# A change to a kernel

A Trainium2 kernel in raw Bass. Each change is traced through the code before it is run; then its result is given, and at the end why.

## The inputs

From the reference program:

~~~python
D_MODEL = 1024
BATCH = 1
SEQ = 256
DEPTH = 2
CHUNK = 64
N_META = 16
Q_BLOCK = 128
EPS = 1e-6
ROPE_THETA = 10000.0
RET_HEADS = 4
RET_QK_DIM = 128
RET_V_DIM = 128
RET_QK_W = RET_HEADS * RET_QK_DIM
RET_WIDTH = RET_HEADS * RET_V_DIM
MLA_HEADS = 4
MLA_NOPE = 128
MLA_ROPE = 64
MLA_V = 128
MLA_Q_RANK = 256
MLA_KV_RANK = 128
MLA_WIDTH = MLA_HEADS * MLA_V
MIX_WIDTH = RET_WIDTH + MLA_WIDTH
IN_SIZES = (RET_QK_W, RET_QK_W, RET_WIDTH, RET_WIDTH, MLA_Q_RANK, MLA_KV_RANK, MLA_ROPE)
D_IN = sum(IN_SIZES)
IN_SPLITS = tuple(int(s) for s in np.cumsum(IN_SIZES)[:-1])
D_FF = 3584
N_EXPERTS = 8
TOP_K = 2
N_DENSE = (DEPTH + 1) // 2
N_MOE = DEPTH // 2
kernel_name = "hybrid_retention_mla_moe_chunk_causal"
_drawn_inputs = setup_inputs
def setup_inputs(seed: int = 0) -> dict:
    key = jax.random.key(seed)
    ks = jax.random.split(key, 24)
    f32 = jnp.float32
    def nrm(k, shape, fan_in):
        return jax.random.normal(k, shape, f32) * (fan_in ** -0.5)
    def gain(k, shape):
        return 1.0 + 0.02 * jax.random.normal(k, shape, f32)
    return {
        "x": jax.random.normal(ks[0], (BATCH, SEQ, D_MODEL), f32),
        "meta_tokens": jax.random.normal(ks[1], (N_META, D_MODEL), f32),
        "attn_norm": gain(ks[2], (DEPTH, D_MODEL)),
        "w_in": nrm(ks[3], (DEPTH, D_MODEL, D_IN), D_MODEL),
        "q_norm": gain(ks[4], (DEPTH, MLA_Q_RANK)),
        "w_uq": nrm(ks[5], (DEPTH, MLA_Q_RANK, MLA_HEADS * (MLA_NOPE + MLA_ROPE)), MLA_Q_RANK),
        "kv_norm": gain(ks[6], (DEPTH, MLA_KV_RANK)),
        "w_ukv": nrm(ks[7], (DEPTH, MLA_KV_RANK, MLA_HEADS * (MLA_NOPE + MLA_V)), MLA_KV_RANK),
        "ret_out_gain": gain(ks[8], (DEPTH, RET_WIDTH)),
        "mla_out_gain": gain(ks[9], (DEPTH, MLA_WIDTH)),
        "w_out": nrm(ks[10], (DEPTH, MIX_WIDTH, D_MODEL), MIX_WIDTH),
        "ffn_norm": gain(ks[11], (DEPTH, D_MODEL)),
        "dense_w_gate": nrm(ks[12], (N_DENSE, D_MODEL, D_FF), D_MODEL),
        "dense_w_up": nrm(ks[13], (N_DENSE, D_MODEL, D_FF), D_MODEL),
        "dense_w_down": nrm(ks[14], (N_DENSE, D_FF, D_MODEL), D_FF),
        "router_w": nrm(ks[15], (N_MOE, D_MODEL, N_EXPERTS), D_MODEL),
        "moe_w_gate": nrm(ks[16], (N_MOE, N_EXPERTS, D_MODEL, D_FF), D_MODEL),
        "moe_w_up": nrm(ks[17], (N_MOE, N_EXPERTS, D_MODEL, D_FF), D_MODEL),
        "moe_w_down": nrm(ks[18], (N_MOE, N_EXPERTS, D_FF, D_MODEL), D_FF),
        "final_norm": gain(ks[19], (D_MODEL,)),
    }
def setup_inputs(seed=0):
    import zlib
    import numpy as np
    out = dict(_drawn_inputs(seed))
    spreads = {}
    factors = {'ret_out_gain': 4.641, 'final_norm': 8.163, 'q_norm': 3.572, 'ffn_norm': 3.396}
    for name, (base, spread) in spreads.items():
        noise = np.random.default_rng([zlib.crc32(name.encode()), seed]).standard_normal(out[name].shape)
        drawn = base * np.exp(spread * noise) if base else spread * noise
        out[name] = __import__('jax').numpy.asarray(drawn.astype(out[name].dtype))
    for name, factor in factors.items():
        out[name] = (out[name] * factor).astype(out[name].dtype)
    return out
~~~

## The kernel

This version passes the check below. Parts that the changes do not touch are left out, as marked.

~~~python
from contextlib import ExitStack
import numpy as np
import concourse.bass as bass
from concourse import mybir
F32 = mybir.dt.float32
F32R = mybir.dt.float32r
I32 = mybir.dt.int32
ALU = mybir.AluOpType
ACT = mybir.ActivationFunctionType
AX = mybir.AxisListType
P = 128
D = 1024
DK = D // P
# ... lines 14 to 20 left out
ROPE = 64
SCALE = (P + ROPE) ** -0.5
DFF = 3584
EXPERTS = 8
CAP = 128
BIG = 1e30
SCRATCH = 13632
GAIN_AT = 10144
UNIT = 2048
# ... lines 30 to 36 stand in the diff
ATTN_UNITS = 18
CHUNKS = DFF // 256
FFN_UNITS = 3 * CHUNKS
DENSE_AT = ATTN_UNITS
ATTN1_AT = ATTN_UNITS + FFN_UNITS
MOE_AT = 2 * ATTN_UNITS + FFN_UNITS
N_UNITS = MOE_AT + EXPERTS * FFN_UNITS
MOE_CHUNKS = DFF // 512
ROUNDS = FRAMES // CAP
# ... lines 46 to 50 left out
C_ID = 4 * L
C_TRI, C_IOTA = C_ID + P, C_ID + 2 * P
C_LOW = C_IOTA + CAP
# ... lines 54 to 56 left out
TILES = [(META, P), (META + P, P), (0, META)]
# ... lines 58 to 79 left out
MOE_ORDER = moe_order()
def is_direct(n):
    return (n - (ATTN1_AT if n >= ATTN1_AT else 0)) in DIRECT
SPLIT_OF = {}
# ... lines 84 to 87 left out
MOE_SPLIT = len(SPLIT_OF)
UNIT_OF = {v: k for k, v in SPLIT_OF.items()} | {MOE_SPLIT + n: MOE_AT + n for n in range(AHEAD)}
def build(nc, stream, h0, gains, router_w, fnorm, consts, out):
    with ExitStack() as ctx:
        def sb(name, shape, dt=F32):
            return ctx.enter_context(nc.sbuf_tensor(name, shape, dt))
        def sem(name):
            return ctx.enter_context(nc.semaphore(name))
# ... lines 96 to 98 left out
        hT = sb("hT", [P, DK, L])
        sq = sb("sq", [P, 8 * L])
# ... lines 101 to 109 left out
        x_hi = parts[:, 0:DK * CAP].rearrange("p (k c) -> p k c", k=DK)
        x_lo = parts[:, DK * CAP:2 * DK * CAP].rearrange("p (k c) -> p k c", k=DK)
# ... lines 112 to 118 left out
        rw_gain = sb("rw_gain", [P, DK, EXPERTS])
        ones = sb("ones", [P, P])[:, :]
        warm = sb("warm", [P, 1])
        eps_sb = sb("eps_sb", [P, 1])
# ... lines 123 to 154 left out
        acc = carve3(2, D)
        hn_tok = carve3(2, D)
        sil_moe, a_moe = carve(512), carve(512)
        ye = carve(D)
        G, G_last = carve3(2, CAP), carve3(2, CAP)
        graded = carve(512)
        route = carve3(EXPERTS, 2)
        nxt = carve(2)
        far = carve3(2, EXPERTS)
        logit, sel, gate = carve3(2, EXPERTS), carve3(2, EXPERTS), carve3(2, EXPERTS)
# ... lines 165 to 170 left out
        res = carve3(2, D)
        dev_tok = carve3(2, 4)
        assert at[0] <= GAIN_AT
        gain_row = scratch[:, GAIN_AT:GAIN_AT + D]
# ... lines 175 to 180 left out
        bank = [ctx.enter_context(nc.psum_tensor(f"bank{i}", [P, 512], F32)) for i in range(8)]
        slot_in = [sem(f"slot_in{i}") for i in range(MOE_SLOTS)]
        direct_used, split_hi, split_lo, w_used = sem("direct_used"), sem("split_hi"), sem("split_lo"), sem("w_used")
        af_ready, mixf_ready, mix_hi = sem("af_ready"), sem("mixf_ready"), sem("mix_hi")
        first_in, first_hi, first_lo = sem("first_in"), sem("first_hi"), sem("first_lo")
        row_hi, row_ready, sq_summed, mla_read = sem("row_hi"), sem("row_ready"), sem("sq_summed"), sem("mla_read")
        eps_ready, mean_ready, mean_rooted = sem("eps_ready"), sem("mean_ready"), sem("mean_rooted")
        g_done, g_scaled, rg_scaled = sem("g_done"), sem("g_scaled"), sem("rg_scaled")
        a_hi_ready = sem("a_hi_ready")
        const_in, fn_in, out_stored = sem("const_in"), sem("fn_in"), sem("out_stored")
# ... lines 191 to 197 stand in the diff
        rot_ready, rope_done = sem("rot_ready"), sem("rope_done")
        c_ready = sem("c_ready")
        sc_done, sc_free, p1_ready, exp_done, p2_ready = (
            sem("sc_done"), sem("sc_free"), sem("p1_ready"), sem("exp_done"), sem("p2_ready"))
        pt_done, pt_free, rs_done, decayed = sem("pt_done"), sem("pt_free"), sem("rs_done"), sem("decayed")
        silu_g, mix_ready, wo_done = sem("silu_g"), sem("mix_ready"), sem("wo_done")
        gu_done, silu_done, a_ready, d_done = sem("gu_done"), sem("silu_done"), sem("a_ready"), sem("d_done")
        link_sem = sem("vector_link")
        lg_done, sel_ready, pos_done = sem("lg_done"), sem("sel_ready"), sem("pos_done")
        gexp_in, gexp_out = sem("gexp_in"), sem("gexp_out")
# ... lines 208 to 214 stand in the diff
        table_set, table_out, slot_ready, pair_ready, slot_out, table_in = (
            sem("table_set"), sem("table_out"), sem("slot_ready"), sem("pair_ready"), sem("slot_out"), sem("table_in"))
        gates_ready, hn_out, rows_in, rows_set = sem("gates_ready"), sem("hn_out"), sem("rows_in"), sem("rows_set")
        acc_out, acc_in = sem("acc_out"), sem("acc_in")
        e_link = sem("expert_link")
        fsq, fstd, res_ready = sem("final_squares"), sem("final_std"), sem("res_ready")
        y_hi_ready, y_lo_ready, fin_eps, fin_scale = sem("y_hi_ready"), sem("y_lo_ready"), sem("fin_eps"), sem("fin_scale")
        graded_ready, last_half = sem("graded_ready"), sem("last_half")
        y_half = sem("y_half")
        def col(c, n=P):
            return c_sb[:, c:c + n]
# ... lines 226 to 260 left out
        def _(sp):
# ... lines 262 to 270 left out
            def load_rows(q):
                sp.dma_start(hT[:, 2 * q:2 * q + 2, :], h0[:, 2 * q:2 * q + 2, :]).then_inc(x_in[q], 16)
# ... lines 273 to 285 left out
            for n in range(3, MOE_AT):
                b = n - ATTN1_AT if n >= ATTN1_AT else n
                load(n, used_cols.get(b, UNIT) if b < ATTN_UNITS else UNIT)
                if n == ATTN1_AT + U_T2:
                    sp.wait_ge(rope_done, 2 * N_ROPES)
                    sp.dma_start(gain_row, fnorm[:, 1, :]).then_inc(gain_in, 16)
            def load_round(r):
                with sp.Fori(0, EXPERTS) as e:
                    it = r * EXPERTS + e
                    for m in range(FFN_UNITS):
                        if m == SLOTS:
                            sp.wait_ge(tok_free, 4)
                        before = SLOTS if 2 <= m < SLOTS else MOE_SLOTS
                        sp.wait_ge(split_lo, it * FFN_UNITS + (MOE_SPLIT + m - before + 1))
# ... lines 300 to 310 left out
            sp.dma_start(out[0:P, :], res[:, 0, :]).then_inc(out_stored, 16)
            sp.wait_ge(res_ready, 2)
            sp.dma_start(out[P:2 * P, 0:512], res[:, 1, 0:512]).then_inc(out_stored, 16)
            sp.wait_ge(last_half, 1)
            sp.dma_start(out[P:2 * P, 512:D], res[:, 1, 512:D]).then_inc(out_stored, 16)
            sp.wait_ge(out_stored, 48)
        @block.gpsimd
        def _(pool):
            nc.gpsimd.memset(ones, 1.0).then_inc(ones_set, 1)
            nc.gpsimd.memset(eps_sb[:], EPS).then_inc(ones_set, 1)
# ... lines 321 to 325 left out
            nc.gpsimd.tensor_tensor(rw_gain[:, :, :], rw_sb[:, :, :], g, ALU.mult).then_inc(rw_ready, 1)
# ... lines 327 to 333 left out
            pool.dma_start(slots, slot_sb[:, :, :]).then_inc(table_out, 16)
            pool.wait_ge(const_in, 16)
            pool.dma_start(acc_rows[FRAMES:FRAMES + CAP, :], c_sb[:, 0:D]).then_inc(acc_out, 16)
            pool.wait_ge(gain_in, 16)
# ... lines 338 to 344 stand in the diff
            pool.wait_ge(pair_ready, 1)
            for n in range(4):
                pool.indirect_dma_start(
                    out=slot_rows, out_offset=bass.IndirectOffsetOnAxis(ap=tok_slot[:, n:n + 1], axis=0),
# ... lines 349 to 354 left out
            pool.dma_start(acc_rows[0:FRAMES, :].rearrange("(t p) d -> p t d", t=2), acc[:, :, :]).then_inc(acc_out, 16)
# ... lines 356 to 366 left out
            def passes(first):
                for n in range(first, first + EXPERTS):
                    pool.wait_ge(gt_done, 2 * n + 2)
# ... lines 370 to 373 left out
            def take_back(count):
                pool.wait_ge(acc_out, 32 + 16 * (count - 1))
                pool.dma_start(acc[:, :, :], acc_rows[0:FRAMES, :].rearrange("(t p) d -> p t d", t=2)).then_inc(acc_in, 16)
# ... lines 377 to 385 left out
        def _(pe):
# ... lines 387 to 393 left out
            def mm(dst, lhsT, rhs, start, stop, inc=None):
                return release(nc.tensor.matmul(dst, lhsT, rhs, start=start, stop=stop), inc)
            def turn(dst, src, inc=None):
                n = src.shape[0]
                return release(nc.tensor.transpose(dst, src, ident[0:n, 0:n]), inc)
# ... lines 399 to 402 left out
            def keep_clock(count, b=6):
                for _ in range(count):
                    mm(bank[b][:, 0:P], ones, ones, True, True)
# ... lines 406 to 408 left out
            def attention(layer):
# ... lines 410 to 453 left out
                def tok_rows(src, t):
                    p0, n = TILES[t]
# ... lines 456 to 520 left out
                def spread(name):
                    odd, h = name[1] == "R", int(name[2])
                    dst = rot_bank(name)
                    pe.wait_ge(pack_ready, 2 * layer + odd + 1)
# ... lines 525 to 554 left out
                for t in range(3):
                    p0, rows = TILES[t]
# ... lines 557 to 596 left out
                p0 = f0
# ... lines 598 to 608 left out
                for d in range(6):
                    wo(d, retained, True)
                if layer == 0:
                    wo(6, latent, False)
                    wo(7, latent, False)
# ... lines 614 to 640 stand in the diff
                    for j, kind in enumerate("gu"):
                        w = [x.rearrange("p (k c) -> p k c", k=DK) for x in split(pe, DENSE_AT + FFN_POS[kind, c])]
                        first = c == 0 and j == 0
                        if c:
                            pe.wait_ge(af_ready if j else g_scaled, c)
                        else:
                            pe.wait_ge(h_added, 8 if j else 6)
                        for k0, k1 in GROUPS if first else [(0, DK)]:
                            if first:
                                pe.wait_ge(row_ready, DK + k1)
# ... lines 651 to 658 left out
                def down(c):
# ... lines 660 to 663 left out
                    for d in range(DK):
                        if c or d >= 4:
                            pe.wait_ge(h_added, 8 + c * DK + d - 3)
# ... lines 667 to 674 left out
                down(CHUNKS - 1)
            def routing():
                pe.wait_ge(sel_ready, 1)
                pe.wait_ge(h_added, 16 + DK * CHUNKS)
                b = bank[2]
                mm(b[:, 0:8], tri, sel[:, 0, :], True, True)
                mm(b[:, 8:16], ones, sel[:, 0, :], True, False)
                mm(b[:, 8:16], tri, sel[:, 1, :], False, True)
# ... lines 683 to 696 stand in the diff
                    turn(bank[7 - d // 4][:, (d % 4) * CAP:(d % 4 + 1) * CAP], x_rows[:, d * P:(d + 1) * P],
                         gt_done if d % 4 == 3 else None)
            def turn_last():
# ... lines 700 to 706 stand in the diff
                    for t in range(2):
                        pe.wait_ge(y_hi_ready, half + 1)
                        mm(bank[2 * half + t][:, :], into_tokens[:, t * P:(t + 1) * P], y_hi[:, c], True, False)
                        pe.wait_ge(y_lo_ready, half + 1)
                        mm(bank[2 * half + t][:, :], into_tokens[:, t * P:(t + 1) * P], y_lo[:, c], False, True, sc_out)
            def expert(it, last=False):
                def ready(key):
                    m = MOE_SPLIT + MOE_ORDER.index(key)
                    pe.wait_ge(split_lo, it * FFN_UNITS + (m + 1))
                    return w_hi[:, m % HSLOTS, :], w_lo[:, m % HSLOTS, :]
# ... lines 717 to 722 stand in the diff
                            end = k == DK - 1
                            mm3(dst[:, :], [x_hi[:, k, :], x_lo[:, k, :]], [x[:, kk, :] for x in w], k == 0, end,
                                e_gu if end and kind == "u" else None)
                        used_up.append((w_used, 1))
                def turn_hidden(c):
                    pe.wait_ge(e_af, it * MOE_CHUNKS + c + 1)
                    for f in range(4):
                        turn(bank[6 if c < MOE_CHUNKS - 1 else 3][:, f * CAP:(f + 1) * CAP], a_moe[:, f * P:(f + 1) * P],
                             at_done if f == 3 else None)
                def down(c):
                    for i in range(2):
# ... lines 734 to 738 left out
                        if i == 0:
                            pe.wait_ge(e_a, it * MOE_CHUNKS + c + 1)
# ... lines 741 to 749 left out
                def down_by_halves():
                    c = MOE_CHUNKS - 1
                    w = [None, None]
                    pe.wait_ge(e_a, it * MOE_CHUNKS + c + 1)
                    for half in range(2):
                        for f in range(4):
                            i = f // 2
                            if half == 0 and f % 2 == 0:
                                w[i] = [x.rearrange("p (f n) -> p f n", f=2) for x in ready(("d", c, i))]
# ... lines 759 to 765 stand in the diff
                    into("g", c)
                    turn_hidden(c - 1)
                    into("u", c)
                    down(c - 1)
# ... lines 770 to 773 left out
                assert not used_up
            pe.wait_ge(ones_set, 4)
            keep_clock(24)
            attention(0)
# ... lines 778 to 786 stand in the diff
                expert(it)
            expert(last, last=True)
            scatter_last()
        @block.scalar
        def _(act):
            A = nc.scalar.activation
            def high(n):
                arrived(act, UNIT_OF[n])
                if n >= HSLOTS:
                    act.wait_ge(w_used, n - HSLOTS + 1)
                A(w_hi[:, n % HSLOTS, :], slot(UNIT_OF[n]), ACT.Copy).then_inc(split_hi, 1)
            def high_half(j):
                act.wait_ge(slot_in[0] if j else first_in, 16)
                c = slice(j * UNIT // 2, (j + 1) * UNIT // 2)
                A(w_hi[:, 0, c], ring[:, 0, c], ACT.Copy).then_inc(split_hi if j else first_hi, 1)
            def row_high(n, k):
                if n:
                    act.wait_ge(h_added, [0, 0, 8 + DK * (CHUNKS - 1)][n] + k + 1)
# ... lines 805 to 808 left out
                A(row(n, k)[0], hT[:, k, :], ACT.Copy, scale=row_gain(n, k)).then_inc(row_hi, 1)
            def row_square(k):
                A(sq3[:, k, :], hT[:, k, :], ACT.Square).then_inc(sq_ready, 1)
            def row_root(n):
                act.wait_ge(ms_done, n + 1)
                A(std[:, 3, :], norm_bank(n)[:, 0:L], ACT.Sqrt, bias=eps_sb[:, 0:1], scale=1.0 / D).then_inc(std_ready, 1)
# ... lines 815 to 829 left out
            def attention(layer):
# ... lines 831 to 836 left out
                def keep(name, dst, rows=P, cols=L):
                    A(dst[:, first_of(name, layer):], src(name, rows, cols), ACT.Copy).then_inc(out_free, 1)
                def keep_square(name, dst, sq_dst):
                    s = src(name)
                    A(dst[:, first_of(name, layer):], s, ACT.Copy)
                    A(sq_dst[:, first_of(name, layer):], s, ACT.Square).then_inc(out_free, 1)
                def mean(name, dst, n):
                    A(dst, src(name), ACT.Copy, scale=1.0 / n).then_inc(out_free, 1)
                def root(name, dst, n):
                    A(dst[:, first_of(name, layer):], src(name), ACT.Sqrt, bias=eps_sb[:, 0:1], scale=1.0 / n).then_inc(out_free, 1)
                def keep_raw(name):
# ... lines 848 to 851 left out
                    half = ROPE // 2 if "pe" in name else P // 2
# ... lines 853 to 865 left out
                def tables(h):
# ... lines 867 to 869 left out
                    A(STy[0:META, h % 2, f0:L], y[0:META, f0:L], ACT.Copy).then_inc(pt_free, 1)
# ... lines 871 to 875 left out
                A(std[:, 2, :], std[:, 3, :], ACT.Square, scale=EPS ** 0.5).then_inc(eps_ready, 1)
# ... lines 877 to 883 left out
                for name in ROPES[2:9]:
                    keep_raw(name)
                    if name == "q1":
                        act.wait_ge(mean_ready, layer + 1)
                        A(std[:, 0:2, :], std[:, 0:2, :], ACT.Sqrt).then_inc(mean_rooted, 1)
# ... lines 889 to 909 left out
                for name in OUTS[OUTS.index("g0"):]:
# ... lines 911 to 930 left out
                    elif name == "bM3":
                        act.wait_ge(mixf_ready, 5 * layer + 1)
                        A(mla_parts[layer][0][:, :, f0:L], qn[:, :, f0:L], ACT.Copy).then_inc(mix_hi, 1)
# ... lines 934 to 937 left out
                for h in range(HEADS):
                    act.wait_ge(mixf_ready, 5 * layer + 2 + h)
                    A(ret_parts[layer][0][:, h, f0:L], qT[:, h, f0:L], ACT.Copy).then_inc(mix_hi, 1)
            def dense():
                for m, (kind, c) in enumerate(FFN_ORDER):
                    n = SPLIT_OF[DENSE_AT] + m + HSLOTS
                    if kind == "u":
                        act.wait_ge(af_ready, c + 1)
                        A(ad_hi[c % 2], a_dense, ACT.Copy).then_inc(a_hi_ready, 1)
                    if m < FFN_UNITS - 1:
                        high(n)
                    if kind == "g":
                        act.wait_ge(g_scaled, c + 1)
                        A(sil_dense, sil_dense, ACT.Silu).then_inc(silu_done, 1)
# ... lines 952 to 962 stand in the diff
                    copy(n)
                A(warm[:, :], eps_sb[:, :], ACT.Sqrt)
                square(2)
                square(3)
                act.wait_ge(tok_sum, 1)
                A(dev_tok[:, :, 2:3], dev_tok[:, :, 2:3], ACT.Sqrt, bias=eps_sb[:, 0:1], scale=1.0 / D).then_inc(tok_std, 1)
                copy(2)
                copy(3)
            def scatter_copy(it):
                act.wait_ge(w_used, it * FFN_UNITS + MOE_SPLIT)
# ... lines 973 to 980 stand in the diff
                def high_of(m):
                    n = MOE_SPLIT + m
                    act.wait_ge(slot_in[m % MOE_SLOTS], it * (16 * FFN_UNITS // MOE_SLOTS) + moe_arrivals(m))
                    act.wait_ge(w_used, it * FFN_UNITS + (n - HSLOTS + 1))
                    A(w_hi[:, n % HSLOTS, :], moe_slot(m), ACT.Copy).then_inc(split_hi, 1)
                def hidden(c):
# ... lines 987 to 994 stand in the diff
                    last = (kind, c, i) == ("d", MOE_CHUNKS - 2, 0)
                    if last:
                        hidden(c + 1)
                    if not final or m + HSLOTS < FFN_UNITS:
                        high_of(m + HSLOTS)
                    if (kind, i) == ("g", 1) and c:
                        hidden(c - 1)
                    if last and not final:
                        take(it + 1)
# ... lines 1004 to 1014 left out
            high(2)
# ... lines 1016 to 1018 left out
            row_root(1)
            high(n + 2)
            dense()
            rows(2)
# ... lines 1023 to 1036 stand in the diff
                expert(it)
            expert(last, final=True)
            for half in range(2):
                act.wait_ge(y_half, half + 1)
                A(y_hi[:, half * 512:(half + 1) * 512], bank[4 + half][:, :], ACT.Copy,
                  scale=slot_gate[:, last + 1, :]).then_inc(y_hi_ready, 1)
                if half == 0:
                    A(warm[:, :], eps_sb[:, :], ACT.Sqrt)
            def square(n):
                half, t = n // 2, n % 2
                c = slice(half * 512, (half + 1) * 512)
                act.wait_ge(acc_added, n + 1)
                A(res[:, t, c], acc[:, t, c], ACT.Square, scale=D ** -0.5, accum_out=fin[:, t, half:half + 1]).then_inc(fsq, 1)
            square(0)
            square(1)
            for t in range(2):
# ... lines 1053 to 1055 left out
                A(fin[:, t, 3:4], fin[:, t, 1:2], ACT.Sqrt, bias=fin[:, t, 2:3]).then_inc(fstd, 1)
            act.wait_ge(graded_ready, 1)
            act.wait_ge(fin_scale, 2)
            A(res[:, 1, 512:D], graded, ACT.Copy, scale=fin[:, 1, 3:4]).then_inc(last_half, 1)
        @block.vector
        def _(dve):
            V = nc.vector
            chain = [0]
            def link(ins, inc=None):
                if inc is not None:
                    ins.then_inc(inc, 1)
                    dve.wait_ge(inc, 1)
                    return
                chain[0] += 1
                ins.then_inc(link_sem, 1)
                dve.wait_ge(link_sem, chain[0])
            def low(n):
                dve.wait_ge(split_hi, n + 1)
                V.tensor_tensor(w_lo[:, n % HSLOTS, :], slot(UNIT_OF[n]), w_hi[:, n % HSLOTS, :].bitcast(F32),
                                ALU.subtract).then_inc(split_lo, 1)
            def low_half(j):
                dve.wait_ge(split_hi if j else first_hi, 1)
                c = slice(j * UNIT // 2, (j + 1) * UNIT // 2)
                V.tensor_tensor(w_lo[:, 0, c], ring[:, 0, c], w_hi[:, 0, c].bitcast(F32),
                                ALU.subtract).then_inc(split_lo if j else first_lo, 1)
            def row_low(n, k):
                dve.wait_ge(row_hi, n * DK + k + 1)
                high_part, low_part = row(n, k)
                V.scalar_tensor_tensor(out=low_part, in0=hT[:, k, :], scalar=row_gain(n, k), in1=high_part.bitcast(F32),
                                       op0=ALU.mult, op1=ALU.subtract).then_inc(row_ready, 1)
# ... lines 1086 to 1093 left out
            def attention(layer):
# ... lines 1095 to 1097 left out
                def rope(r):
# ... lines 1099 to 1109 left out
                    V.tensor_tensor(dst, raw[:, r % 3, c], cos, ALU.mult).then_inc(link_sem, 1)
# ... lines 1111 to 1113 left out
                    V.tensor_tensor(rot[:, c], turned[:, r % 3, c], sin, ALU.mult).then_inc(rot_ready, 1)
                    dve.wait_ge(link_sem, chain[0])
                    dve.wait_ge(rot_ready, layer * N_ROPES + r + 1)
                    if name == "kpe":
                        link(V.tensor_tensor(dst, dst, rot[:, c], ALU.add))
                        V.tensor_tensor(dst, dst, r_row[:, :], ALU.mult).then_inc(rope_done, 1)
# ... lines 1120 to 1147 left out
                def decay(h):
# ... lines 1149 to 1152 left out
                    V.tensor_tensor(STy[0:META, s, f0:L], bank[5 + 2 * s][0:META, f0:L], t2[0:META, h * L + f0:(h + 1) * L],
                                    ALU.mult).then_inc(decayed, 1)
                def rest(j):
# ... lines 1156 to 1160 left out
                    V.tensor_tensor(dst, full, high_part.bitcast(F32), ALU.subtract).then_inc(mix_ready, 1)
# ... lines 1162 to 1171 left out
                V.tensor_tensor(std[:, 0:2, :], std[:, 0:2, :], std[:, 2:3, :].to_broadcast([P, 2, L]), ALU.add).then_inc(mean_ready, 1)
# ... lines 1173 to 1203 left out
                V.reciprocal(sq3[:, 0, f0:L], sq3[:, 0, f0:L]).then_inc(pack_ready, 1)
# ... lines 1205 to 1207 left out
                V.tensor_tensor(rg[:, 0:3, f0:L], rg[:, 0:3, f0:L], r_row[:, f0:L].unsqueeze(1).to_broadcast([P, 3, L - f0]),
                                ALU.mult).then_inc(rg_scaled, 1)
# ... lines 1210 to 1217 left out
                V.tensor_tensor(rg[:, 3, f0:L], rg[:, 3, f0:L], r_row[:, f0:L], ALU.mult).then_inc(rg_scaled, 1)
                dve.wait_ge(out_free, o_("sR", layer) + 1)
                V.reciprocal(sq3[:, 2, f0:L], sq3[:, 2, f0:L]).then_inc(pack_ready, 1)
# ... lines 1221 to 1227 left out
                for h in range(HEADS):
                    dve.wait_ge(out_free, o_(f"bR{h}", layer) + 1)
                    V.tensor_tensor(qT[:, h, f0:L], qT[:, h, f0:L], std[:, h, f0:L], ALU.mult).then_inc(mixf_ready, 1)
# ... lines 1231 to 1233 left out
                p0 = f0
                for d in range(DK):
                    if layer == 0 and d == 6:
                        row_low(1, 3)
                        row_low(1, 4)
                    dve.wait_ge(wo_done, DK * layer + d + 1)
                    V.tensor_tensor(hT[:, d, p0:L], hT[:, d, p0:L], bank[(d + 4) % 8][:, p0:L], ALU.add).then_inc(h_added, 1)
                    if layer == 0 and 2 <= d < 5:
# ... lines 1242 to 1247 stand in the diff
                    row_low(1, 6)
# ... lines 1249 to 1254 stand in the diff
                        dve.wait_ge(d_done, c * DK + d + 1)
                        if d == 0:
                            dve.wait_ge(h_added, 8 + c * DK)
                        V.tensor_tensor(hT[:, d, :], hT[:, d, :], bank[4 + d % 4][:, 0:L], ALU.add).then_inc(h_added, 1)
                for m, (kind, c) in enumerate(FFN_ORDER):
                    n = SPLIT_OF[DENSE_AT] + m + HSLOTS
                    if kind == "g":
                        dve.wait_ge(g_done, c + 1)
                        V.tensor_tensor(sil_dense[:, 0, :], bank[0][:, 0:L], r_row[:, :], ALU.mult)
                        V.tensor_tensor(sil_dense[:, 1, :], bank[1][:, 0:L], r_row[:, :], ALU.mult).then_inc(g_scaled, 1)
                    if kind == "u":
# ... lines 1266 to 1271 left out
                        V.tensor_tensor(a_dense[:, 1, :], bank[3][:, 0:L], sil_dense[:, 1, :], ALU.mult).then_inc(af_ready, 1)
# ... lines 1273 to 1275 left out
                        V.tensor_tensor(ad_lo[c % 2], a_dense, ad_hi[c % 2].bitcast(F32), ALU.subtract).then_inc(a_ready, 1)
                        if c:
                            add(c - 1, range(4, 8))
                    if m < FFN_UNITS - 2:
                        low(n)
                for d in range(DK):
                    add(CHUNKS - 1, (d,))
                    if d:
                        row_low(2, d - 1)
                row_low(2, DK - 1)
            def routing():
# ... lines 1287 to 1301 stand in the diff
                V.tensor_scalar(far, sel, -4096.0, 4096.0, ALU.mult, ALU.add)
                V.tensor_scalar(oh1, rank, 0.0, None, ALU.is_equal)
# ... lines 1304 to 1325 stand in the diff
                for t in range(2):
                    x = V.tensor_scalar(G_last[:, t, :], col(C_IOTA, CAP), nxt[:, t:t + 1], None, ALU.is_equal)
                x.then_inc(g_ready, 1)
                V.tensor_scalar(rounds_sb[:, 1:2], cnt[:, 1:2], -EXPERTS / CAP, EXPERTS - 1.0, ALU.mult, ALU.add)
                V.tensor_scalar(rounds_sb[:, 0:1], cnt[:, 0:1], float(CAP), 1.0, ALU.is_gt, ALU.add).then_inc(rounds_ready, 1)
                for i, oh in ((0, oh1), (1, oh2)):
                    link(V.tensor_tensor(gate, oh, logit, ALU.mult))
# ... lines 1333 to 1343 stand in the diff
                    link(V.tensor_tensor(placed, oh, place, ALU.mult))
                    link(V.tensor_reduce(slot_f[:, :, i:i + 1], placed, axis=AX.X, op=ALU.add))
                link(V.tensor_scalar(slot_up, slot_f, float(CAP * SLOT_COLS), float(EXPERTS - CAP * SLOT_COLS), ALU.is_ge, ALU.mult))
                V.tensor_tensor(tok_slot[:, :].rearrange("p (t i) -> p t i", t=2), slot_f, slot_up, ALU.add).then_inc(slot_ready, 1)
                dve.wait_ge(gexp_out, 1)
                link(V.tensor_scalar(v12[:, :, 3:4], v12[:, :, 2:3], 1.0, None, ALU.add))
                link(V.reciprocal(v12[:, :, 3:4], v12[:, :, 3:4]))
                link(V.tensor_tensor(v12[:, :, 2:3], v12[:, :, 2:3], v12[:, :, 3:4], ALU.mult))
                pair_gate = tok_pair[:, :, 1:2].bitcast(F32).rearrange("p (t i) n -> p t i n", t=2)
                V.tensor_copy(pair_gate[:, :, 0, :], v12[:, :, 3:4])
                V.tensor_copy(pair_gate[:, :, 1, :], v12[:, :, 2:3]).then_inc(pair_ready, 1)
            def take(n):
# ... lines 1356 to 1364 stand in the diff
                a = acc[:, t, half * 512:(half + 1) * 512]
                V.tensor_tensor(a, a, bank[j][:, :], ALU.add).then_inc(acc_added, 1)
            def expert(it, final=False):
                def low_of(m):
                    n = MOE_SPLIT + m
                    dve.wait_ge(split_hi, it * FFN_UNITS + (n + 1))
                    V.tensor_tensor(w_lo[:, n % HSLOTS, :], moe_slot(m), w_hi[:, n % HSLOTS, :].bitcast(F32),
                                    ALU.subtract).then_inc(split_lo, 1)
                def hidden(c):
# ... lines 1374 to 1381 stand in the diff
                    last = (kind, c, i) == ("d", MOE_CHUNKS - 2, 0)
                    if last:
                        hidden(c + 1)
                    if not final or m + HSLOTS < FFN_UNITS:
                        low_of(m + HSLOTS)
                    if (kind, i) == ("g", 1) and c:
# ... lines 1388 to 1414 left out
            def y_low(half):
                c = slice(half * 512, (half + 1) * 512)
                dve.wait_ge(y_hi_ready, half + 1)
                V.scalar_tensor_tensor(out=y_lo[:, c], in0=bank[4 + half][:, :], scalar=slot_gate[:, last + 1, :],
                                       in1=y_hi[:, c].bitcast(F32), op0=ALU.mult, op1=ALU.subtract).then_inc(y_lo_ready, 1)
# ... lines 1420 to 1430 left out
            V.tensor_tensor(graded, acc[:, 1, 512:D], fn_sb[:, 512:D], ALU.mult).then_inc(graded_ready, 1)
            for t in range(2):
                dve.wait_ge(fstd, t + 1)
                V.reciprocal(fin[:, t, 3:4], fin[:, t, 3:4]).then_inc(fin_scale, 1)
                dve.wait_ge(fin_scale, t + 1)
                c = slice(0, 512 if t else D)
                V.scalar_tensor_tensor(out=res[:, t, c], in0=acc[:, t, c], scalar=fin[:, t, 3:4], in1=fn_sb[:, c],
                                       op0=ALU.mult, op1=ALU.mult).then_inc(res_ready, 1)
# ... lines 1439 to 1483 left out
    for layer in range(2):
# ... lines 1485 to 1502 left out
        for n, (kind, c) in enumerate(FFN_ORDER):
# ... lines 1504 to 1509 left out
        for n, (kind, c, i) in enumerate(MOE_ORDER):
# ... lines 1511 to 1531 left out
~~~

## The check

Each version is built for the chip and then run in the instruction-level simulator with its race detector on. The run must end, and the outputs must be finite and agree with the reference within bounds. A version can fail by a data race, a semaphore race, a deadlock, NaN or inf, wrong values, a read of memory that it has not written, or a refusal by the build. The simulator fills memory that was never written with NaN and refuses most reads of bytes that still belong to an earlier tile.

## Change 1, to the kernel above

~~~diff
--- before.py
+++ after.py
@@ -30,7 +30,7 @@
 SLOTS = 6
 HSLOTS = 3
 MOE_SLOTS = SLOTS + 1
-AHEAD = HSLOTS - 1
+AHEAD = HSLOTS
 UQ_COLS, UKV_COLS = 1536, 1024
 DECAY, MASK = 384, 416
 T1_COLS, T2_COLS = HEADS * DECAY + MASK, HEADS * L
@@ -191,7 +191,7 @@
         x_in, gains_in, rw_in = [sem(f"x_in{q}") for q in range(4)], sem("gains_in"), sem("rw_in")
         gain_in, rw_ready, tok_sum, tok_std, tokhn_ready = (
             sem("gain_in"), sem("rw_ready"), sem("tok_sum"), sem("tok_std"), sem("tokhn_ready"))
-        pack_ready, tok_square = sem("pack_ready"), sem("tok_square")
+        pack_ready, tok_square, gained_ready = sem("pack_ready"), sem("tok_square"), sem("gained_ready")
         ones_set = sem("ones_set")
         sq_ready, ms_done, std_ready, h_added = sem("sq_ready"), sem("ms_done"), sem("std_ready"), sem("h_added")
         out_done, out_free = sem("out_done"), sem("out_free")
@@ -208,7 +208,7 @@
         tok_done, tok_free = sem("tok_done"), sem("tok_free")
         rounds_ready = sem("rounds_ready")
         e_gu, e_silu, e_a = sem("e_gu"), sem("e_silu"), sem("e_a")
-        e_af, at_done, e_ahi, e_xhi, y_zero = sem("e_af"), sem("at_done"), sem("e_ahi"), sem("e_xhi"), sem("y_zero")
+        e_af, at_done, e_ahi, e_xhi, r_ready = sem("e_af"), sem("at_done"), sem("e_ahi"), sem("e_xhi"), sem("r_ready")
         ye_ready, sc_out, acc_added = sem("ye_ready"), sem("sc_out"), sem("acc_added")
         gwt_done, gwt_ready, g_ready, gt_done, xg_ready = (
             sem("gwt_done"), sem("gwt_ready"), sem("g_ready"), sem("gt_done"), sem("xg_ready"))
@@ -338,7 +338,12 @@
             pool.wait_ge(tok_free, 4)
             nc.gpsimd.memset(x_rows, 0.0).then_inc(rows_set, 1)
             pool.dma_start(fn_sb, fnorm[:, 0, :]).then_inc(fn_in, 16)
-            pool.wait_ge(tokhn_ready, 4)
+            pool.wait_ge(gained_ready, 4)
+            pool.wait_ge(r_ready, 1)
+            for t in range(2):
+                nc.gpsimd.tensor_tensor(hn_tok[:, t, :], res[:, t, :], dev_tok[:, t, 3:4].to_broadcast([P, D]),
+                                        ALU.mult).then_inc(tokhn_ready, 1)
+            pool.wait_ge(tokhn_ready, 2)
             pool.dma_start(hn_rows.rearrange("(t p) d -> p t d", t=2), hn_tok[:, :, :]).then_inc(hn_out, 16)
             pool.wait_ge(table_out, 16)
             pool.wait_ge(slot_ready, 1)
@@ -614,27 +619,30 @@
                     wo(6, retained, True)
                     wo(7, retained, True)
                 else:
+                    logits(0, 4)
                     wo(6, [*latent, *retained], True)
-                    tokens(0)
+                    turn_tokens(0)
+                    logits(4, 6)
                     wo(7, [*latent, *retained], True)
-                    tokens(1)
-            def tokens(part):
-                added = 8 + DK * CHUNKS
-                k0, k1 = (0, 6) if part == 0 else (6, 8)
-                if part == 0:
+                    logits(6, 8)
+                    turn_tokens(1)
+            added = 8 + DK * CHUNKS
+            def logits(k0, k1):
+                if k0 == 0:
                     pe.wait_ge(rw_ready, 1)
+                    pe.wait_ge(h_added, added + 4)
                 for k in range(k0, k1):
                     pe.wait_ge(h_added, added + k + 1)
-                    if k == 0:
-                        pe.wait_ge(h_added, added + 6)
                     for t in range(2):
                         p0 = TILES[t][0]
-                        mm(bank[t][:, 0:EXPERTS], hT[:, k, p0:p0 + P], rw_gain[:, k, :],
+                        mm(bank[6 + t][:, 0:EXPERTS], hT[:, k, p0:p0 + P], rw_gain[:, k, :],
                            k == 0, k == DK - 1, lg_done if t == 1 and k == DK - 1 else None)
+            def turn_tokens(part):
+                pe.wait_ge(h_added, added + (DK if part else 6))
                 for t in range(2):
                     p0 = TILES[t][0]
                     for i in range(4):
-                        turn(bank[4 + 2 * part + t][:, i * P:(i + 1) * P], hT[:, part * 4 + i, p0:p0 + P],
+                        turn(bank[4 * part + t][:, i * P:(i + 1) * P], hT[:, part * 4 + i, p0:p0 + P],
                              tok_done if i == 3 else None)
             def dense():
                 def gate_up(c):
@@ -683,14 +691,18 @@
                 mm(b[:, 16:24], ones, sel[:, 0, :], True, False)
                 mm(b[:, 16:24], ones, sel[:, 1, :], False, True, pos_done)
             def gather_first():
+                pe.wait_ge(g_ready, 1)
+                for half in range(2):
+                    pe.wait_ge(gained_ready, 2 * half + 2)
+                    for i in range(4):
+                        d = 4 * half + i
+                        for t in range(2):
+                            mm(bank[7 - half][:, i * CAP:(i + 1) * CAP], res[:, t, d * P:(d + 1) * P],
+                               G[:, t, :], t == 0, t == 1, gt_done if i == 3 and t == 1 else None)
+                    if half == 0:
+                        turn_last()
+                pe.wait_ge(gwt_ready, 1)
                 pe.wait_ge(tok_free, 4)
-                pe.wait_ge(g_ready, 1)
-                for d in range(DK):
-                    if d % 4 == 0:
-                        pe.wait_ge(tokhn_ready, 2 * (d // 4) + 2)
-                    for t in range(2):
-                        mm(bank[7 - d // 4][:, (d % 4) * CAP:(d % 4 + 1) * CAP], hn_tok[:, t, d * P:(d + 1) * P],
-                           G[:, t, :], t == 0, t == 1, gt_done if d % 4 == 3 and t == 1 else None)
             def turn_rows(it):
                 pe.wait_ge(rows_in, it * 16 + 16)
                 for d in range(DK):
@@ -700,7 +712,6 @@
                 pe.wait_ge(g_ready, 2)
                 for t in range(2):
                     turn(bank[3][:, t * P:(t + 1) * P], G_last[:, t, :], gwt_done if t else None)
-                pe.wait_ge(gwt_ready, 1)
             def scatter_last():
                 for half in range(2):
                     c = slice(half * 512, (half + 1) * 512)
@@ -717,6 +728,8 @@
                 def into(kind, c):
                     dst = bank[(0 if kind == "g" else 2) + c % 2]
                     for i in range(2):
+                        if (kind, c) == ("g", 0):
+                            pe.wait_ge(xg_ready, it * 2 + i + 1)
                         w = [x.rearrange("p (k c) -> p k c", k=4) for x in ready((kind, c, i))]
                         for kk in range(4):
                             k = 4 * i + kk
@@ -759,7 +772,6 @@
                             a = [x[c % 2][:, f * CAP:(f + 1) * CAP] for x in (ae_hi, ae_lo)]
                             mm3(bank[4 + half][:, :], a, [x[:, f % 2, half * 512:(half + 1) * 512] for x in w[i]],
                                 False, f == 3, y_half if f == 3 else None)
-                pe.wait_ge(xg_ready, it + 1)
                 into("g", 0)
                 into("u", 0)
                 for c in range(1, MOE_CHUNKS):
@@ -778,9 +790,8 @@
             dense()
             attention(1)
             routing()
-            keep_clock(8, 3)
+            keep_clock(4, 3)
             gather_first()
-            turn_last()
             pe.wait_ge(rounds_ready, 1)
             last = pe.value_load(rounds_sb[0:1, 1:2], min_val=EXPERTS - 1, max_val=PASSES - 1)
             with pe.Fori(0, last) as it:
@@ -952,11 +963,11 @@
             def turn_copies():
                 def copy(n):
                     part, t = n // 2, n % 2
-                    A(acc[:, t, part * 512:(part + 1) * 512], bank[4 + n][:, :], ACT.Copy).then_inc(tok_free, 1)
+                    A(acc[:, t, part * 512:(part + 1) * 512], bank[n if part == 0 else 2 + n][:, :], ACT.Copy).then_inc(tok_free, 1)
                 def square(n):
                     part, t = n // 2, n % 2
                     act.wait_ge(tok_done, n + 1)
-                    A(sq[:, n * 512:(n + 1) * 512], bank[4 + n][:, :], ACT.Square,
+                    A(sq[:, n * 512:(n + 1) * 512], bank[n if part == 0 else 2 + n][:, :], ACT.Square,
                       accum_out=dev_tok[:, t, part:part + 1]).then_inc(tok_square, 1)
                 for n in range(2):
                     square(n)
@@ -973,8 +984,8 @@
                 act.wait_ge(acc_out, it * 16 + 16)
                 A(ye[:, 0:512], bank[4][:, :], ACT.Copy, scale=slot_gate[:, it, :])
                 A(ye[:, 512:1024], bank[5][:, :], ACT.Copy, scale=slot_gate[:, it, :]).then_inc(ye_ready, 1)
-            def take(n):
-                for j in range(2):
+            def take(n, halves=range(2)):
+                for j in halves:
                     act.wait_ge(gt_done, n * 2 + j + 1)
                     A(x_hi[:, 4 * j:4 * j + 4, :], bank[7 - j][:, :].rearrange("p (a b) -> p a b", a=4), ACT.Copy).then_inc(e_xhi, 1)
             def expert(it, final=False):
@@ -987,8 +998,7 @@
                     act.wait_ge(at_done, it * MOE_CHUNKS + c + 1)
                     A(ae_hi[c % 2], bank[6 if c < MOE_CHUNKS - 1 else 3][:, :], ACT.Copy).then_inc(e_ahi, 1)
                 scatter_copy(it)
-                high_of(AHEAD)
-                for m, (kind, c, i) in enumerate(MOE_ORDER[:-1]):
+                for m, (kind, c, i) in enumerate(MOE_ORDER):
                     if (kind, i) == ("u", 1):
                         act.wait_ge(e_gu, it * MOE_CHUNKS + c + 1)
                         A(sil_moe, bank[c % 2][:, :], ACT.Silu).then_inc(e_silu, 1)
@@ -1023,14 +1033,15 @@
             high(SPLIT_OF[ATTN1_AT] + 2)
             attention(1)
             high(MOE_SPLIT - 1)
-            for n in range(AHEAD):
-                high(MOE_SPLIT + n)
+            high(MOE_SPLIT)
+            high(MOE_SPLIT + 1)
             turn_copies()
+            high(MOE_SPLIT + 2)
+            take(0, (0,))
             act.wait_ge(gexp_in, 1)
             A(v12[:, :, 2:3], v12[:, :, 2:3], ACT.Exp).then_inc(gexp_out, 1)
+            take(0, (1,))
             A(warm[:, :], eps_sb[:, :], ACT.Silu)
-            take(0)
-            act.wait_ge(y_zero, 1)
             act.wait_ge(rounds_ready, 1)
             last = act.value_load(rounds_sb[0:1, 1:2], min_val=EXPERTS - 1, max_val=PASSES - 1)
             with act.Fori(0, last) as it:
@@ -1242,6 +1253,8 @@
                         row_low(1, d - 2)
                     elif layer == 0 and d == 6:
                         row_low(1, 5)
+                    if d == 6 and layer == 1:
+                        gained(0)
                     if d in (2, 4) or (d == 6 and layer == 1):
                         low(b + 12 + d // 2)
                 if layer == 0:
@@ -1249,6 +1262,12 @@
                     row_low(1, 7)
                     low(b + 15)
                     sum_squares(1)
+            def gained(part):
+                dve.wait_ge(gain_in, 16)
+                s = slice(part * 512, (part + 1) * 512)
+                for t in range(2):
+                    dve.wait_ge(tok_done, 2 * part + t + 1)
+                    V.tensor_tensor(res[:, t, s], bank[4 * part + t][:, :], gain_row[:, s], ALU.mult).then_inc(gained_ready, 1)
             def dense():
                 def add(c, ds):
                     for d in ds:
@@ -1287,15 +1306,15 @@
                 E = EXPERTS
                 dve.wait_ge(lg_done, 1)
                 for t in range(2):
-                    x = V.tensor_copy(logit[:, t, :], bank[t][:, 0:E])
+                    x = V.tensor_copy(logit[:, t, :], bank[6 + t][:, 0:E])
                 link(x)
                 la = logit.unsqueeze(2).to_broadcast([P, 2, E, E])
                 lb = logit.unsqueeze(3).to_broadcast([P, 2, E, E])
-                low = col(C_LOW, E * E).rearrange("p (a b) -> p a b", a=E).unsqueeze(1).to_broadcast([P, 2, E, E])
+                earlier = col(C_LOW, E * E).rearrange("p (a b) -> p a b", a=E).unsqueeze(1).to_broadcast([P, 2, E, E])
                 ca, cb = [x.rearrange("p (t a) b -> p t a b", t=2) for x in (cmp_a, cmp_b)]
                 V.tensor_tensor(ca, la, lb, ALU.is_gt)
                 link(V.tensor_tensor(cb, la, lb, ALU.is_equal))
-                link(V.tensor_tensor(cb, cb, low, ALU.mult))
+                link(V.tensor_tensor(cb, cb, earlier, ALU.mult))
                 link(V.tensor_tensor(ca, ca, cb, ALU.add))
                 link(V.tensor_reduce(rank, ca, axis=AX.X, op=ALU.add))
                 link(V.tensor_scalar(sel, rank, 2.0, None, ALU.is_lt), sel_ready)
@@ -1304,22 +1323,17 @@
                 link(V.tensor_scalar(oh2, rank, 1.0, None, ALU.is_equal))
                 dve.wait_ge(tok_square, 4)
                 V.tensor_tensor(dev_tok[:, :, 2:3], dev_tok[:, :, 0:1], dev_tok[:, :, 1:2], ALU.add).then_inc(tok_sum, 1)
+                gained(1)
                 dve.wait_ge(pos_done, 1)
                 for t in range(2):
                     x = V.tensor_tensor(route[:, 0:E, t], far[:, t, :], bank[2][:, t * E:(t + 1) * E], ALU.add)
                 link(x)
+                dve.wait_ge(tok_std, 1)
+                link(V.reciprocal(dev_tok[:, :, 3:4], dev_tok[:, :, 2:3]), r_ready)
                 for t in range(2):
-                    x = V.tensor_scalar(G[:, t, :], col(C_IOTA, CAP), route[:, 0, t:t + 1], None, ALU.is_equal)
+                    x = V.tensor_scalar(G[:, t, :], col(C_IOTA, CAP), route[:, 0, t:t + 1], dev_tok[:, t, 3:4],
+                                        ALU.is_equal, ALU.mult)
                 x.then_inc(g_ready, 1)
-                dve.wait_ge(tok_std, 1)
-                link(V.reciprocal(dev_tok[:, :, 3:4], dev_tok[:, :, 2:3]))
-                dve.wait_ge(gain_in, 16)
-                for half in range(2):
-                    dve.wait_ge(tok_free, 2 * half + 2)
-                    for t in range(2):
-                        s = slice(half * 512, (half + 1) * 512)
-                        V.scalar_tensor_tensor(out=hn_tok[:, t, s], in0=acc[:, t, s], scalar=dev_tok[:, t, 3:4],
-                                               in1=gain_row[:, s], op0=ALU.mult, op1=ALU.mult).then_inc(tokhn_ready, 1)
                 link(V.tensor_reduce(cnt[:, 0:1], bank[2][:, 16:24], axis=AX.X, op=ALU.max))
                 link(V.tensor_scalar(cnt[:, 1:2], cnt[:, 0:1], float(CAP), -float(CAP), ALU.is_gt, ALU.mult))
                 link(V.tensor_scalar(nxt, route[:, EXPERTS - 1, :], cnt[:, 1:2], None, ALU.add))
@@ -1333,11 +1347,10 @@
                     link(V.tensor_reduce(v12[:, :, i:i + 1], gate, axis=AX.X, op=ALU.add))
                 link(V.tensor_tensor(v12[:, :, 2:3], v12[:, :, 1:2], v12[:, :, 0:1], ALU.subtract))
                 V.tensor_tensor(v12[:, :, 2:3], v12[:, :, 2:3], dev_tok[:, :, 3:4], ALU.mult).then_inc(gexp_in, 1)
-                link(V.memset(bank[4][:, :], 0.0))
-                V.memset(bank[5][:, :], 0.0).then_inc(y_zero, 1)
                 dve.wait_ge(gwt_done, 1)
                 V.tensor_copy(into_tokens, bank[3][:, 0:FRAMES]).then_inc(gwt_ready, 1)
                 take(0)
+                low(MOE_SPLIT + 2)
                 link(V.scalar_tensor_tensor(out=place, in0=route[:, 0:E, 0:2].rearrange("p e t -> p t e"), scalar=float(SLOT_COLS),
                                        in1=col(C_IOTA, E).unsqueeze(1).to_broadcast([P, 2, E]), op0=ALU.mult, op1=ALU.add))
                 for i, oh in ((0, oh1), (1, oh2)):
@@ -1356,9 +1369,8 @@
                 for j in range(2):
                     dve.wait_ge(e_xhi, n * 2 + j + 1)
                     d = slice(4 * j, 4 * j + 4)
-                    x = V.tensor_tensor(x_lo[:, d, :], bank[7 - j][:, :].rearrange("p (a b) -> p a b", a=4),
-                                        x_hi[:, d, :].bitcast(F32), ALU.subtract)
-                x.then_inc(xg_ready, 1)
+                    V.tensor_tensor(x_lo[:, d, :], bank[7 - j][:, :].rearrange("p (a b) -> p a b", a=4),
+                                    x_hi[:, d, :].bitcast(F32), ALU.subtract).then_inc(xg_ready, 1)
             def add_out(j):
                 dve.wait_ge(sc_out, j + 1)
                 half, t = j // 2, j % 2
@@ -1374,8 +1386,7 @@
                     dve.wait_ge(e_ahi, it * MOE_CHUNKS + c + 1)
                     V.tensor_tensor(ae_lo[c % 2], bank[6 if c < MOE_CHUNKS - 1 else 3][:, :], ae_hi[c % 2].bitcast(F32),
                                     ALU.subtract).then_inc(e_a, 1)
-                low_of(AHEAD)
-                for m, (kind, c, i) in enumerate(MOE_ORDER[:-1]):
+                for m, (kind, c, i) in enumerate(MOE_ORDER):
                     if (kind, i) == ("u", 1):
                         dve.wait_ge(e_silu, it * MOE_CHUNKS + c + 1)
                         V.tensor_tensor(a_moe, bank[2 + c % 2][:, :], sil_moe, ALU.mult).then_inc(e_af, 1)
~~~

### Trace

**1. The hunks.**
- `AHEAD` goes from 2 to 3, so `UNIT_OF` gains split `MOE_SPLIT+2`.
- New semaphore `gained_ready`; `y_zero` is replaced by `r_ready`.
- Pool now writes `hn_tok = res * dev_tok[:,t,3:4]`; `tokhn_ready` counts 2.
- PE: `tokens` splits into `logits` (banks 6, 7) and `turn_tokens` (banks 0, 1, then 4, 5).
- `gather_first` reads `res`, calls `turn_last` after half 0, and ends on `gwt_ready` and `tok_free>=4`.
- `turn_last` loses its `gwt_ready` wait.
- The `xg_ready` wait moves into `into("g",0)` as `it*2+i+1`.
- `keep_clock(4,3)`; the outer `turn_last` call is removed.
- ACT `copy`/`square` read banks 0, 1, 4, 5; `take` gains `halves`.
- ACT and DVE `expert` lose the leading `high_of`/`low_of(AHEAD)` and loop over all of `MOE_ORDER`.
- ACT prologue: `high(MOE_SPLIT+2)` is added, `take(0)` is split, `act.wait_ge(y_zero,1)` is removed.
- DVE: new `gained(part)` writes `res`; `G` is scaled by the reciprocal; the memsets of banks 4, 5 are removed; `low(MOE_SPLIT+2)` is added; `xg_ready` rises per half.

**2. Logits in banks 6, 7.** The `wo` result d sits in `bank[(d+4)%8]`, so d=2,3 use banks 6, 7. `pe.wait_ge(h_added, added+4)` covers DVE's adds d=0..3 before the first write. `turn_tokens(0)` writes banks 0, 1 (d=4,5) behind `added+6`. `turn_tokens(1)` writes banks 4, 5 (d=0,1) behind `added+8`. `wo(6)`, `wo(7)` use banks 2, 3, so the open logit groups in 6, 7 meet no other `start=True`. No collision here.

**3. Cycle through `gained(0)`?** DVE runs it after add d=6 and waits `tok_done` 1, 2. PE raises those in `turn_tokens(0)`, needing only `added+6`. `logits(4,6)` needs `added+6`, `wo(7)` follows, then add d=7 gives `added+8`. The chain advances.

**4. ACT and DVE on the same bank.** ACT does `act.wait_ge(tok_done, n+1)` then squares `bank[0]`, and copies it next. DVE does `dve.wait_ge(tok_done, 2*part+t+1)` then reads `bank[4*part+t]`, which for part 0, t=0 is `bank[0]`. Both are released by `tok_done>=1`, and no printed wait ties `gained_ready` to ACT or `tok_square`/`tok_free` to `gained(0)`. In the passing code only ACT read these banks, and DVE read `acc` behind `tok_free`.

For part 1, `gained(1)` follows `dve.wait_ge(tok_square,4)`, which orders it after the squares. But DVE raises `tok_sum` just before it, and ACT continues `act.wait_ge(tok_sum,1)`, Sqrt, `copy(2)`, `copy(3)`, reading banks 4, 5 while `gained(1)` reads the same two.

The Trainium skill, "PSUM — Partial Sum Buffer", states that two engines on one bank and quadrant collide, a ScalarE read with a VectorE read included, with wrong data for the readers. All 128 partitions are read by both. This is an unordered bank conflict on banks 0, 1 and again on 4, 5.

**5. `routing` in bank 2 and the gather.** Bank 2 (d=6) is covered by `h_added >= 16+DK*CHUNKS`. The gather writes banks 7, 6 after `g_ready>=1`, raised after DVE's linked logit copies. `res` is read behind `gained_ready` 2 and 4, matching columns 0:512 and 512:1024. `G` now holds the reciprocal, so `res*G` equals the old `hn_tok*G`; `link(..., r_ready)` orders the scalar read. Values agree.

**6. `turn_last` inside the gather.** It waits `g_ready>=2`, raised by DVE after `G_last`, which needs nothing later from PE. DVE then waits `gwt_done`, copies, raises `gwt_ready`, and `take(0)` waits `e_xhi` 1, 2. ACT's `take(0,(1,))` sits behind `gexp_in`, raised before DVE's `take`. PE's second half needs `gained_ready>=4`, already given. No cycle forms. `into("u",1)` on bank 3 stays behind `gwt_ready`.

**7. `high(MOE_SPLIT+2)`.** It waits `w_used >= MOE_SPLIT`, that is, PE's use of split `MOE_SPLIT-1`, an attention unit. It also needs arrival of unit `MOE_AT+2`. SP holds `before = SLOTS` for m=2, waiting `split_lo >= MOE_SPLIT-3`, long met. `arrived` is left out, so its count for this unit cannot be checked. DVE's `low(MOE_SPLIT+2)` follows `take(0)`; PE's `ready(m=2)` waits for it.

**8. Split counts per pass.** `FFN_UNITS` = 42. Before: 2 ahead, then `high_of(2)` plus m+3 for m=0..40, giving 2..43. After: 3 ahead, m+3 for m=0..41, giving 3..44. Each pass still raises 42. `high_of(44)` waits `w_used >= it*42+MOE_SPLIT+42`, the release of this pass's last unit; the release lines and `moe_arrivals(44)` are left out. In the final pass `m+3<42` stops at 41. Counts are consistent.

**9. `xg_ready`.** Two increments per take: it=0 waits 1, 2; it=7 waits 15, 16. `x_hi[:,k]` for k=4i..4i+3 matches half i. But `turn_hidden(0)` on bank 6 comes after both waits, so that reuse holds.

**10. The removed memsets.** Three things go: the zeroing of banks 4, 5, `y_zero`, and ACT's wait. `scatter_copy(0)` reads `bank[4]`, `bank[5]` scaled by `slot_gate[:,0,:]`. The banks now hold transposed tokens, finite and written. Whether column 0 of `slot_gate` or its destination makes this harmless lies in omitted lines; the dummy rows `acc_rows[FRAMES:FRAMES+CAP]` suggest a discard area. `scatter_copy(0)` follows ACT's `take`, hence `gt_done`, hence `gained_ready>=4`, so it is ordered after `gained(1)`. The start flag of `down(0)` is left out. If it were false, the expert output could accumulate onto tokens where the bits are still set, since the same skill page says an fp32 transpose sets the bits. No verdict rests on that.

**11. `res` before the final phase.** `res` is carved after lines 165 to 170, which are left out; it may share scratch bytes with other carved buffers. Its first write under this name is `gained(0)`, ahead of every read. Aliasing with attention operands still in use by `wo(7)` cannot be judged.

**12. Pool.** `tensor_tensor` reads SBUF only, which is legal for GpSimd. It waits `gained_ready>=4` and `r_ready`, and the DMA waits `tokhn_ready>=2`. The `x_rows` memset stays behind `tok_free>=4`. Nothing open.

**13. Weighing.** Counts, waits and values hold on the printed lines. The fault of step 4 is met first, at the end of attention in layer 1: ACT's `square(0)`/`copy(0)` and DVE's `gained(0)` both read bank 0 on the same `tok_done` count, and `copy(2)`, `copy(3)` overlap `gained(1)`. No printed line orders them on any schedule. The doubts of steps 10 and 11 come later or depend on omitted lines. The remaining uncertainty is whether a read-against-read bank conflict is reported; if it is not, the version likely passes. The forecast is a PSUM bank conflict.

Verdict before the run: it fails with a data race (chance of passing: 33 in 100).

### Result

The version failed with a data race.

~~~text
PsumBankConflict: PSUM bank conflict (core 0): Activation READ(bank0) and the earlier DVE READ(bank0) both use PSUM bank 0, partitions 0-31, and nothing orders them: the earlier instruction is DVE instruction #533 and engine Activation is only synchronized with DVE instructions through #531.
Prior Instruction I-9397 : DVE TensorTensor wait:S[tok_done]>=1 out=[dt.float32@scratch_set+7574:[[13632, 128], [1, 512]]] in=[dt.float32@bank0_set:[[512, 128], [1, 512]], dt.float32@scratch_set+10144:[[13632, 128], [1, 512]]] op=AluOpType.mult  update:S[gained_ready]++1
Current Instruction I-7653 : ACT Activation wait:S[tok_done]>=1 out=[dt.float32@sq_set:[[2176, 128], [1, 512]], dt.float32@scratch_set+9622:[[13632, 128], [1, 1]]] in=[dt.float32@bank0_set:[[512, 128], [1, 512]], 0, 1, 0] func=ActivationFunctionType.Square  update:S[tok_square]++1
~~~

## Trying a fix

Step 4 found this. DVE instruction #533 is `gained(0)` reading bank0, and I-7653 is ACT's `square(0)`, both waiting only `tok_done`>=1. The repair must put each `gained` read after ACT's last read of that bank; `tok_free` counts exactly those copies and covers part 1 too.

~~~diff
--- before.py
+++ after.py
@@ -1267,5 +1267,5 @@
                 s = slice(part * 512, (part + 1) * 512)
                 for t in range(2):
-                    dve.wait_ge(tok_done, 2 * part + t + 1)
+                    dve.wait_ge(tok_free, 2 * part + t + 1)
                     V.tensor_tensor(res[:, t, s], bank[4 * part + t][:, :], gain_row[:, s], ALU.mult).then_inc(gained_ready, 1)
             def dense():
~~~

`copy(n)` follows `square(n)` on ACT, so `tok_free` puts `gained` after both reads of banks 0, 1, 4 and 5. `gained(0)` now waits for ACT, which needs PE's turns but nothing from the blocked DVE on the printed lines; `tok_sum` is raised before `gained(1)`. A cycle through a left-out wait is unlikely. The larger risk is an early `res` write over scratch bytes still in use, a fault the first one could hide. A pass is likelier than not. Chance of passing: 73 in 100.

The patched version passed the check.

The pass confirms that ordering `gained` behind `tok_free` cures the fault and that no left-out wait closes a cycle; the version was not run on a chip. One phrase is too wide: "ACT's last read of that bank". ACT reads banks 0 and 1 again for `sil_moe`, and 4 and 5 in `scatter_copy`; in banks 0 and 1 the copy is its last read of these tokens. "Must" is too strict as well: the rule asks only for an order, so `gained` could also come first, with ACT's later reads of the bank waiting for it. DVE gives up reading alongside ACT. The part 1 wait was not tested alone.

## Why change 1 failed

The rule is in the Trainium skill, "PSUM — Partial Sum Buffer": two engines may not use one bank and 32-partition quadrant at once, read against read included.

In the original kernel ACT alone read the turned tokens, in `bank[4 + n]`, and DVE read `acc` behind `tok_free`.

A chip would be harmed whenever the reads overlap in time: that page reports error status 1004 and mostly wrong data for colliding readers.

The trace in hindsight. Step 4 decided it, naming the banks and the shared count.

One sentence there is false: "In the passing code only ACT read these banks". The turned tokens then sat in `bank[4 + n]`, banks 4 to 7, and DVE read banks 0 and 1 for the logits. The counts of steps 2, 7, 8 and 9 recount correctly.

The message settles step 13's doubt: a read-against-read conflict is reported. Steps 7, 8, 10 and 11 rested in part on left-out lines. The patched version still has the lines they questioned, which clears those doubts in the simulator, not on the chip.

To carry over. When a change makes a second engine read or write a PSUM bank, check that a semaphore orders that access against every access of the first engine to that bank and quadrant, reads included. Two waits on the same producer count do not order the two readers.
